# A change to a kernel

A Trainium2 kernel in raw Bass. Each change is traced through the code before it is run; then its result is given, and at the end why.

## The inputs

From the reference program:

~~~python
D_MODEL = 1024
BATCH = 1
SEQ = 256
DEPTH = 1
DEC_BATCH = 8
DEC_SEQ = 1
PAST_LEN = 1024
PAGE_SIZE = 128
GDN_HEADS = 8
GDN_DK = 128
GDN_DV = 128
CONV_WIDTH = 4
GDN_CHUNK = 64
GDN_QK_W = GDN_HEADS * GDN_DK
GDN_V_W = GDN_HEADS * GDN_DV
CONV_DIM = 2 * GDN_QK_W + GDN_V_W
MLA_HEADS = 8
Q_LORA = 512
KV_LORA = 512
QK_NOPE = 128
QK_ROPE = 64
V_HEAD = 128
MLA_V_W = MLA_HEADS * V_HEAD
ROPE_THETA = 10000.0
Q_BLOCK = 128
ATTN_SCALE = (QK_NOPE + QK_ROPE) ** -0.5
N_EXPERTS = 32
TOP_K = 4
D_EXPERT = 1024
SWIGLU_LIMIT = 7.0
SWIGLU_ALPHA = 1.702
EXPERT_BLOCK = 128
NORM_EPS = 1e-6
IN_SIZES = (CONV_DIM, GDN_V_W, GDN_HEADS, GDN_HEADS, Q_LORA, KV_LORA, QK_ROPE, D_MODEL, D_MODEL)
IN_COLS = CONV_DIM + GDN_V_W + 2 * GDN_HEADS + Q_LORA + KV_LORA + QK_ROPE + 2 * D_MODEL
kernel_name = 'hybrid_gdn_mla_moe_adaln_step'
~~~

The reference program's inputs, by name, type and shape:

~~~text
x_prompt: float32 [1, 256, 1024]
x_sample: float32 [8, 1, 1024]
c_prompt: float32 [1, 1024]
c_sample: float32 [8, 1024]
cache_kv: float32 [1, 80, 128, 512]
cache_pe: float32 [1, 80, 128, 64]
state_ssm: float32 [1, 8, 8, 128, 128]
state_conv: float32 [1, 8, 3, 3072]
page_table: int32 [8, 8]
norm_mix_w: float32 [1, 1024]
norm_ffn_w: float32 [1, 1024]
w_ada: float32 [1, 1024, 6144]
b_ada: float32 [1, 6144]
w_in: float32 [1, 1024, 7248]
conv_w: float32 [1, 3072, 4]
A_log: float32 [1, 8]
dt_bias: float32 [1, 8]
gdn_norm_w: float32 [1, 128]
w_o_gdn: float32 [1, 1024, 1024]
q_norm_w: float32 [1, 512]
kv_norm_w: float32 [1, 512]
w_uq: float32 [1, 512, 1536]
w_uk: float32 [1, 8, 512, 128]
w_uv: float32 [1, 8, 512, 128]
w_o_mla: float32 [1, 1024, 1024]
w_out: float32 [1, 1024, 1024]
w_router: float32 [1, 1024, 32]
b_router: float32 [1, 32]
w_gu: float32 [1, 32, 1024, 2048]
b_gu: float32 [1, 32, 2048]
w_dn: float32 [1, 32, 1024, 1024]
b_dn: float32 [1, 32, 1024]
w_ada_final: float32 [1024, 2048]
b_ada_final: float32 [2048]
norm_final_w: float32 [1024]
~~~

## The kernel

This version passes the check below. Parts that the changes do not touch are left out, as marked.

~~~python
from contextlib import ExitStack
import numpy as np
import concourse.bass as bass
from concourse import mybir
F32 = mybir.dt.float32
I32 = mybir.dt.int32
ALU = mybir.AluOpType
ACT = mybir.ActivationFunctionType
AX = mybir.AxisListType.X
AXY = mybir.AxisListType.XY
P = 128
D = 1024
KD = D // P
NPR = 256
NSA = 8
T = NPR + NSA
H = 8
CONVT = 3 * H
RING = 6
# ... lines 20 to 23 left out
ROPE = 64
# ... lines 25 to 31 left out
NX = NJ1 - NE
FAR = 1024.0
LEVELS = 7
QK_V = (slice(0, 2 * H), slice(2 * H, 3 * H))
MOD_PRE = 10
CUM = 320
LAT_BANKS = (6, 7, 2, 3, 6, 7, 4, 5)
L2_BANKS = (4, 5, 6, 7)
VALUE_BANKS = (2, 3, 0, 1)
# ... lines 41 to 48 stand in the diff
C_U = C_FIRST
C_STR, C_PERM = C_U + P, C_U + 2 * P
C_LEV = C_PERM + P
C_COS = C_LEV + LEVELS * P
C_SIN = C_COS + T
C_NEG = C_SIN + T
C_IOTA = C_NEG + 384
C_J = C_IOTA + SLOT
C_J64 = C_J + NJ1
# ... lines 58 to 63 left out
S_NMIX, S_NFFN, S_NFIN = 0, 8, 16
S_NQ, S_NKV, S_NGDN = 24, 28, 32
S_BADA = 33
S_ALOG = S_BADA + 64
# ... lines 68 to 70 left out
S_WSM = S_CW + CONVT * 4
WSM = 16 + ROPE + 32
S_CT = S_WSM + KD * WSM
NSMALL = S_CT + KD * 32
ADA, QKV, ADA2, SSM, ZZ, CQ, CKV, UQN, UQR, UV, UK, UKT = 0, 4, 10, 22, 24, 26, 27, 28, 29, 30, 31, 32
KV_AT = (UKT + 1, UKT + 7, UKT + 13, UKT + 19)
OG, GA, GB = KV_AT[0] + 4, KV_AT[1] + 4, KV_AT[2] + 4
UV2 = KV_AT[3] + 4
OM, WO = UV2 + 1, UV2 + 3
# ... lines 80 to 86 stand in the diff
def build_program(nc, t):
    ctx = ExitStack()
    with ctx:
        def sb(name, shape, dt=F32):
            return ctx.enter_context(nc.sbuf_tensor(name, shape, dt))
        def sem(name):
            return ctx.enter_context(nc.semaphore(name))
        ring = [sb(f"ring{i}", [P, CH]) for i in range(RING)]
        con = sb("con_sb", [P, NCONST])
        small = sb("small_sb", [P, NSMALL])
        xT = sb("xT_sb", [P, KD, T])
        hT = sb("hT", [P, KD, T])
        mod = sb("mod", [P, 64, 9])
        regA = sb("regA", [P, CONVT * T])
        regB = sb("regB", [P, H, T])
        samp = regB[:, 0:3, :].rearrange("p a b -> p (a b)")[:, 0:CONVT * 32].rearrange("p (m j b) -> p m j b", m=CONVT, j=4)
# ... lines 103 to 105 left out
        bank = [banks[:, i, :] for i in range(8)]
# ... lines 107 to 110 left out
        before = con[:, C_STR:C_STR + P]
# ... lines 112 to 115 left out
        cT = small[:, S_CT:S_CT + KD * 32].rearrange("p (k c) -> p k c", k=KD)
        wsm = small[:, S_WSM:S_WSM + KD * WSM].rearrange("p (k c) -> p k c", k=KD)
        convw = small[:, S_CW:S_CW + CONVT * 4].rearrange("p (m j) -> p m j", j=4)
        qkvT = regA[:, :].rearrange("p (m t) -> p m t", t=T)
        oG = regB
        def cut(reg, at, *shape):
# ... lines 122 to 124 left out
            v = reg[:, at:at + n]
# ... lines 126 to 134 left out
        rsb = cut(regC, 2900, 2, T)
        modA = cut(regC, 2300, KD, 9)
        convp = sb("convp", [P, CONVT, 3])
        smt = cut(regC, 2500, 2, CONVT, NSA)
# ... lines 139 to 162 left out
        blocks = ((slice(0, BL), slice(0, BL)), (slice(BL, P), slice(BL, P)))
# ... lines 164 to 236 left out
        ahead_half = hT[:, :, :].rearrange("p k t -> p (k t)")[:, 0:CH // 2]
# ... lines 238 to 244 left out
        x32 = cut(regC, 0, CONVT, 32)
# ... lines 246 to 256 left out
        slot_in = [sem(f"slot_in{i}") for i in range(RING)]
        dve_line = sem("dve_line")
        act_line = sem("act_line")
        root_ready = sem("root_ready")
# ... lines 261 to 263 left out
        mod_evac = sem("mod_evac")
        mod_row = sem("mod_row")
        mod_turned = sem("mod_turned")
        h_ready = sem("h_ready")
        proj_ready = sem("proj_ready")
# ... lines 269 to 282 left out
        def stage(name):
            if name not in names:
                names[name] = sem(name)
            return names[name]
        once_steps = {
            "pe_steps": ("ab_made", "cum_ready", "oss_turned", "kpe_ready", "kpe_turned", "qlat_ready", "ltok_ready", "os_ready", "shw_ready", "os_turned", "shl_ready", "logits", "cols", "lg_ready"),
            "act_steps": ("qk_sig", "v_sig", "x32_ready", "krow_copied", "kpe_copied", "osr_copied", "os_copied", "shrow_copied"),
            "dve_steps": ("upad_zero", "qk_silu", "v_silu", "cum_read", "kpe_rot", "shw_biased", "lT_copied", "sdiag_ready", "rsc_ready", "v8_ready", "e1h_ready", "m1_ready", "items_ready"),
            "pool_steps": ("x32_zero",),
        }
        def once(name):
            for line, steps in once_steps.items():
                if name in steps:
                    return stage(line), steps.index(name) + 1
        block = ctx.enter_context(nc.Block())
        used = {}
# ... lines 299 to 305 stand in the diff
            used[ZZ + i] = (stage("z_ready"), 4 * (i + 1))
        used[CQ] = (stage("lat_ready"), 4)
        used[CKV] = (stage("lat_ready"), 8)
        used[UQN] = (stage("q_ready"), 8)
        used[UQR] = (stage("q_ready"), 12)
        used[UK] = (stage("kn_ready"), 8)
        used[UV] = (stage("vt_ready"), 4)
        used[UKT] = once("qlat_ready")
        for b in range(NSA):
            used[kv_chunk(b, 0)] = (stage("st_ready"), b // 4 + 1)
            used[kv_chunk(b, 1)] = (stage("ol_ready"), b // 4 + 1)
        used[UV2] = once("os_ready")
        for i in range(2):
            used[OG + i] = (stage("out_ready"), 4 * (i + 1))
            used[GA + i] = (stage("out_ready"), 8 + 4 * (i + 1))
            used[GB + i] = (stage("out_ready"), 16 + 4 * (i + 1))
            used[OM + i] = (stage("out_ready"), 24 + 4 * (i + 1))
            used[WO + i] = (stage("out_ready"), 32 + 4 * (i + 1))
        arrive = {}
        count = [0] * RING
        for n in range(NCH):
            count[n % RING] += 16 * (PAGES if n in KV_OF else 1)
            arrive[n] = count[n % RING]
        moe_base = list(count)
        def weights(pe, n):
            pe.wait_ge(slot_in[n % RING], arrive[n])
            return ring[n % RING][:, :].rearrange("p (k c) -> p k c", c=512)
        pe_mm = nc.tensor.matmul
# ... lines 334 to 339 left out
        def chunk_k(n, m, k):
            return ring[n % RING][:, k * 512 + m * P:k * 512 + (m + 1) * P]
# ... lines 342 to 362 left out
        SROW = slice(64, 64 + NSA)
        GROW = slice(64, 64 + NSA + 1)
        tok_tiles = ((0, slice(0, P)), (1, slice(0, P)), (2, SROW))
# ... lines 366 to 381 left out
        def moe_loads(sp):
            def load(c, e):
                if c < 4:
                    src = wgu[bass.ds(e, 1), :, CH * c:CH * (c + 1)].rearrange("a p n -> p (a n)")
                    sp.dma_start(ring[c][:, :], src).then_inc(slot_in[c], 16)
                else:
                    src = wdn[bass.ds(e, 1), c - 4, :, :].rearrange("a p n -> p (a n)")
                    sp.dma_start(ring[c][:, :], src).then_inc(slot_in[c], 16)
            for c in range(RING):
                sp.wait_ge(*used[NCH - RING + c])
# ... lines 392 to 399 left out
            def later_chunks(j, e):
                for c in range(1, RING):
# ... lines 402 to 413 left out
            sp.dma_start(ring[1][:, CH // 2:CH], wgu[1, :, CH + CH // 2:2 * CH]).then_inc(slot_in[1], 16)
            for c in range(2, RING):
# ... lines 416 to 428 left out
        def moe_tensor(pe, more_gates, more_selections, more_products):
            def gather_tile(i, r, first):
                for y in range(2):
                    mm = pe_mm(bank[2][SLOT * y:SLOT * (y + 1), :], lhsT=self_[r, i, :],
                               rhs=h2tok[r, i, 4 * y:4 * y + 4, :].rearrange("p k c -> p (k c)"),
                               start=first, stop=(i == 1), skip_group_check=True)
                return mm
            def gather_prompt():
                for i in range(2):
                    mm = gather_tile(i, slice(0, P), False)
                mm.then_inc(gathered, 1)
            def turn_gathered(first, last):
                for q in range(first, last):
                    mm = pe.transpose(bank[3][:, P * q:P * (q + 1)], gtok[:, P * q:P * (q + 1)], ident)
                return mm
            def scatter(j):
                pe.wait_ge(ytok_copied, j + 1)
                pe.wait_ge(selT_copied, j + 1)
                for q in range(4):
# ... lines 448 to 450 left out
                    for y in range(2):
                        r = slice(SLOT * y, SLOT * (y + 1))
# ... lines 453 to 461 left out
            def item(j):
                pe.wait_ge(hg_ready, j + 1)
                for c in range(4):
                    if isinstance(j, int) and j == 1 and c == 0:
                        pe.wait_ge(inputs_in, 96)
                    elif isinstance(j, int) or c > 0:
                        pe.wait_ge(slot_in[c], j * 16 + (moe_base[c] + 16))
                    else:
                        pe.wait_ge(slot_in[c], j * 16 + moe_base[c])
                    for kk in range(2):
# ... lines 472 to 475 left out
                        for x in range(4):
                            mm = pe_mm(bank[x // 2][SLOT * (x % 2):SLOT * (x % 2 + 1), :],
                                       lhsT=hg[:, k % 4, SLOT * (k // 4):SLOT * (k // 4 + 1)],
                                       rhs=weights_k[:, HALF * x:HALF * (x + 1)],
                                       start=(k == 0), stop=False, skip_group_check=True)
# ... lines 481 to 490 left out
                for x in range(4):
                    u, y = x // 2, x % 2
                    mm = pe_mm(bank[u][SLOT * y:SLOT * (y + 1), :], lhsT=pick[NE * u:NE * (u + 1), :],
                               rhs=brow[NE * u:NE * (u + 1), HALF * y:HALF * (y + 1)], start=False, stop=True, skip_group_check=True)
# ... lines 495 to 511 left out
                for m in range(8):
                    c = 4 + m // 4
                    if m % 4 == 0:
                        pe.wait_ge(slot_in[c], j * 16 + (moe_base[c] + 16))
# ... lines 516 to 519 left out
                    for y in range(2):
                        mm = pe_mm(bank[5][SLOT * y:SLOT * (y + 1), :], lhsT=actT[:, m % 4, SLOT * (m // 4):SLOT * (m // 4 + 1)],
                                   rhs=ring[c][:, D * (m % 4) + HALF * y:D * (m % 4) + HALF * (y + 1)],
                                   start=(m == 0), stop=(m == 7), skip_group_check=True)
# ... lines 524 to 530 left out
            for q in range(4):
                if q == 3:
                    pe.wait_ge(stage("x2_ready"), 2)
                for y in range(2):
                    r = slice(SLOT * y, SLOT * (y + 1))
                    mm = pe_mm(bank[LAST_BANKS[q] + y][:, 0:T], lhsT=ytok[r, P * q:P * (q + 1)], rhs=selT[r, :], start=True, stop=True)
                mm.then_inc(scattered, 1)
        def moe_scalar(act):
# ... lines 539 to 543 left out
            def item(j):
                act.wait_ge(gmin_ready, j + 1)
                A(sgm[:, :], gmn[:, :], ACT.Sigmoid, scale=1.702).then_inc(sig_ready, 1)
# ... lines 547 to 560 left out
        def moe_vector(dve, further_blocks):
# ... lines 562 to 574 left out
            choose(slice(0, 1)).then_inc(sel_new, 1)
            further_blocks()
            def item(j):
# ... lines 578 to 586 left out
                for i, r in tok_tiles:
                    ins = V.tensor_scalar(selg[r, i, :, :], iota[r, :].unsqueeze(1).to_broadcast([r.stop - r.start, 2, SLOT]),
# ... lines 589 to 603 left out
        ssm_view = [ring[(SSM + i) % RING][:, :].rearrange("p (h b v) -> p h b v", h=4, b=NSA) for i in range(2)]
        @block.sync
        def _(sp):
            sp.dma_start(small[:, 0:S_WSM], t["small"][:, 0:S_WSM]).then_inc(inputs_in, 16)
            sp.dma_start(small[:, S_CT:NSMALL], t["small"][:, S_CT:NSMALL]).then_inc(inputs_in, 16)
            sp.dma_start(xT[:, :, :], t["xT"]).then_inc(inputs_in, 16)
            sp.dma_start(con[:, 0:C_FIRST], t["con"][:, 0:C_FIRST]).then_inc(inputs_in, 16)
            phys = {}
            def read_pages(samples):
                for b in samples:
                    phys[b] = [sp.value_load(pages_sb[0:1, b * PAGES + i:b * PAGES + i + 1], min_val=0, max_val=NPHYS - 1) for i in range(PAGES)]
            def load_rotary(b):
                if b >= 4:
                    sp.wait_ge(stage("pe_used"), b - 3)
                for i in range(PAGES):
# ... lines 619 to 627 stand in the diff
                if n == KV_AT[0]:
                    sp.wait_ge(stage("rest_in"), 48)
                    read_pages(range(4))
                elif n == OG + 1:
                    read_pages((4, 5))
                elif n == KV_AT[1]:
                    load_rotary(4)
                    load_rotary(5)
                elif n == GA:
                    read_pages((6, 7))
                elif n == KV_AT[2]:
                    load_rotary(6)
                    load_rotary(7)
                if n >= RING:
                    sp.wait_ge(*used[n - RING])
                    if SSM <= n - RING < SSM + 2:
                        sp.wait_ge(stage("oss_ready"), n - RING - SSM + 1)
                dst = ring[n % RING]
                if n in KV_OF:
# ... lines 647 to 650 left out
                        sp.wait_ge(stage("ssmp_stored"), 16)
                    for i in range(PAGES):
                        sp.dma_start(dst[:, 512 * i:512 * i + 512], src[bass.ds(phys[b][i], 1), :, :].rearrange("a p c -> p (a c)")
                                     ).then_inc(slot_in[n % RING], 16)
                    if what == 0 and b < 4:
                        load_rotary(b)
                elif n == UQR:
                    sp.dma_start(dst[:, 0:2048], t["wpre"][wp_index(n), :, 0:2048]).then_inc(slot_in[n % RING], 16)
# ... lines 659 to 669 stand in the diff
        def _(pe):
            pe.wait_ge(inputs_in, 64)
            pe.wait_ge(sq_ready, 1)
            for k in range(KD):
                mm = pe_mm(bank[4][:, 0:T], lhsT=ones, rhs=hT[:, k, :], start=(k == 0), stop=(k == KD - 1))
            mm.then_inc(ss_ready, 1)
            def idle_products(b, n):
                for i in range(n):
# ... lines 678 to 681 left out
            def modulate(i, b):
                n = ada_chunk(i)
                weights(pe, n)
                for k in range(KD):
                    for q in range(4):
                        mm = pe_mm(bank[b][32 * q:32 * q + 32, 0:P], lhsT=cT[:, k, :], rhs=chunk_k(n, q, k),
                                   start=(k == 0), stop=(k == KD - 1))
                mm.then_inc(mod_ready, 1)
# ... lines 690 to 723 stand in the diff
                        mm = pe.transpose(bank[6][0:b - a, 16 * i:16 * i + 16], rsb[0:2 * H, 1, a:b], ident[0:2 * H, 0:2 * H])
                    mm.then_inc(ab_ready, 1)
                if m == 2 * H + 4:
                    pe.wait_ge(l2sq, 2 * H)
                    for i in range(2 * H):
                        mm = pe_mm(group_sum(i, slice(0, NPR)), lhsT=row_sum(i // 4, 4), rhs=sqb[:, i, :], start=(i < 4), stop=(i >= 2 * H - 4),
                                   skip_group_check=True)
                    mm.then_inc(l2ss, 1)
                if m == 2 * H + 5:
                    pe.wait_ge(l2sq, 2 * H + 1)
                    for i in range(2 * H):
# ... lines 735 to 741 stand in the diff
                for k in range(KD):
                    mm = pe_mm(bank[m % 4][:, 0:T], lhsT=chunk_k(n, m % 4, k), rhs=hT[:, k, :],
                               start=(k == 0), stop=(k == KD - 1))
                mm.then_inc(proj_ready, 1)
            def spread(i):
                if i >= 4:
                    pe.wait_ge(l2done, i - 3)
                r = slice(32 * (i % 4), 32 * (i % 4) + 4)
                pe_mm(bank[L2_BANKS[i % 4]][:, 0:T], lhsT=ident[r, 32 * (i % 4) + i // 4:32 * (i % 4) + i // 4 + 1].to_broadcast([4, P]),
                      rhs=rsb[r, 0, :], start=True, stop=True).then_inc(l2ss, 1)
# ... lines 752 to 757 left out
            pe.wait_ge(proj_evac, CONVT)
            modulate(4, 0)
            modulate(5, 1)
            turn_mod(4, 2)
            spreads(4)
            pe.wait_ge(mod_row, 5)
            modulate(6, 0)
            turn_mod(5, 3)
            spreads(8)
            pe.wait_ge(mod_row, 6)
            modulate(7, 1)
            pe.wait_ge(mod_evac, 5)
            turn_mod(6, 2)
            spreads(12)
            pe.wait_ge(mod_row, 7)
            modulate(8, 0)
            pe.wait_ge(mod_evac, 6)
            turn_mod(7, 3)
# ... lines 776 to 782 left out
            pe.wait_ge(mod_row, 8)
            modulate(9, 1)
            pe.wait_ge(mod_evac, 7)
            turn_mod(8, 2)
            for c in range(2):
                tok = slice(c * P, (c + 1) * P)
                def products(g):
# ... lines 790 to 792 left out
                    if g == 1 and c == 0:
                        pe.wait_ge(mod_evac, MOD_PRE)
                    for i in range(4):
                        h = 4 * g + i
                        mm = pe_mm(bank[b0][:, i * P:(i + 1) * P], lhsT=g_tok[:, c, h:h + 1].to_broadcast([P, P]), rhs=upto, start=True, stop=True)
                    mm.then_inc(stage("gd_prod"), 1)
                    for i in range(4):
                        h = 4 * g + i
                        pe_mm(bank[b0 + 1][:, i * P:(i + 1) * P], lhsT=beta_tok[:, c, h:h + 1].to_broadcast([P, P]), rhs=ident, start=True, stop=True)
                    if g == 0 and c == 0:
                        pe.wait_ge(mod_evac, 8)
                        turn_mod(9, 3)
# ... lines 805 to 823 left out
                def block_products(out, left, right):
                    for i in range(4):
                        for rows, cols in blocks:
                            s = slice(i * BL, (i + 1) * BL)
# ... lines 828 to 833 left out
                for i in range(MOD_GDN):
                    modulate(first + i, 4 + i)
                for g in range(2):
                    turn_mod(first + g, 7, P * g)
# ... lines 838 to 840 left out
                turn_mod(first + 2, 7, P * 2)
                for lv in range(1, LEVELS - 1):
# ... lines 843 to 847 left out
                    for g in range(2):
# ... lines 849 to 856 left out
                        if lv == 1 and g == 1:
                            pe.wait_ge(mod_evac, first + MOD_GDN)
# ... lines 859 to 875 left out
                for g in range(2):
                    pe.wait_ge(stage("x_done"), updated(c, LEVELS - 1, 0, g))
                    for i in range(4):
                        s = slice(i * P, (i + 1) * P)
                        mm = pe_mm(bank[4 + g][:, s], lhsT=XTf[:, g, s], rhs=VB[:, g, s], start=True, stop=True)
                    if c == 1:
                        for i in range(4):
                            s = slice(i * P, (i + 1) * P)
# ... lines 884 to 961 left out
            for h in range(H):
                mm = pe_mm(bank[3][32 * (h % 4):32 * (h % 4) + 2, 0:T], lhsT=row_sum(h // 4, 2), rhs=oM[:, h, :], start=(h < 4), stop=(h >= 4),
                           skip_group_check=True)
# ... lines 965 to 1007 left out
            for m in range(12):
                n = UQN if m < 8 else UQR
                pe.wait_ge(slot_in[n % RING], arrive[n])
# ... lines 1011 to 1027 left out
            pe.wait_ge(slot_in[UV % RING], arrive[UV])
            wv = ring[UV % RING][:, :].rearrange("p (c n) -> p c n", c=LORA)
            for i in VALUE_BANKS:
# ... lines 1031 to 1033 left out
                if i == 2:
                    pe.wait_ge(root_ready, 5)
# ... lines 1036 to 1040 left out
            pe.wait_ge(slot_in[UK % RING], arrive[UK])
# ... lines 1042 to 1050 left out
            pe.wait_ge(slot_in[UKT % RING], arrive[UKT])
# ... lines 1052 to 1068 left out
            def new_scores(q):
                bs = range(4 * q, 4 * q + 4)
                for b in bs:
                    half = slice(ROPE * (b % 4 // 2), ROPE * (b % 4 // 2 + 1))
# ... lines 1073 to 1083 left out
            for h in range(H + 1):
                if h < H:
                    s = bank[h % 2]
                    pe.wait_ge(stage("kn_evac"), h + 1)
                    half = slice(64 * (h % 2), 64 * (h % 2) + 64)
# ... lines 1089 to 1093 left out
                    pe_mm(s[:, P:384], lhsT=qpeT[half, h // 2, P:NPR], rhs=kpeT[half, 0:NPR], start=False, stop=True).then_inc(stage("pa_scores"), 1)
# ... lines 1095 to 1123 left out
            def logits(y):
                pe.wait_ge(stage("normed"), NORM_STEPS + 1 + 4 * (y + 1))
# ... lines 1126 to 1157 left out
            for q in range(2):
# ... lines 1159 to 1162 left out
                for b in bs:
                    pe.wait_ge(slot_in[kv_chunk(b, 0) % RING], arrive[kv_chunk(b, 0)])
                for y in range(2):
                    for k in range(LORA):
                        for b in bs:
                            r = group_of(b, H)
                            kt = ring[kv_chunk(b, 0) % RING][:, :].rearrange("p (g c s) -> p g c s", g=PAGES, c=LORA)
                            mm = pe_mm(bank[y][r, :], lhsT=qlatT[:, k, b, :], rhs=kt[:, 4 * y:4 * y + 4, k, :],
                                       start=False, stop=(k == LORA - 1), skip_group_check=True)
# ... lines 1172 to 1181 left out
                for b in bs:
                    pe.wait_ge(slot_in[kv_chunk(b, 1) % RING], arrive[kv_chunk(b, 1)])
                for g in range(PAGES):
                    for b in bs:
                        r = slice(32 * (b % 4), 32 * (b % 4) + 32)
                        pe_mm(bank[6][r, :], lhsT=pT[:, g, r], rhs=ring[kv_chunk(b, 1) % RING][:, 512 * g:512 * (g + 1)],
                              start=(g == 0), stop=False, skip_group_check=True)
                for b in bs:
                    r = slice(32 * (b % 4), 32 * (b % 4) + 32)
                    mm = pe_mm(bank[6][r, :], lhsT=pT9[0:NSA, r], rhs=lat_tok[0:NSA, :], start=False, stop=True, skip_group_check=True)
# ... lines 1192 to 1200 left out
            pe.wait_ge(slot_in[UV2 % RING], arrive[UV2])
            pe.wait_ge(stage("ol_copied"), 2)
            wv2 = ring[UV2 % RING][:, :].rearrange("p (c n) -> p c n", c=LORA)
            for g in range(2):
                for k in range(LORA):
                    for j in range(4):
                        h = 4 * g + j
                        mm = pe_mm(bank[0][32 * j:32 * j + NSA, P * g:P * (g + 1)], lhsT=olat[:, k, h, :], rhs=wv2[:, k, h * P:(h + 1) * P],
                                   start=(k == 0), stop=(k == LORA - 1), skip_group_check=True)
            mm.then_inc(once("os_ready")[0], 1)
            for k in range(KD):
                pe_mm(bank[2][0:NSA + 1, 0:NE], lhsT=mod[:, 24 + k, :], rhs=wsm[:, k, 16 + ROPE:WSM], start=(k == 0), stop=(k == KD - 1))
            for k in range(KD):
                mm = pe_mm(bank[1 + 2 * (k // 4)][0:NSA + 1, P * (k % 4):P * (k % 4 + 1)], lhsT=mod[:, 24 + k, :], rhs=ident, start=True, stop=True)
# ... lines 1215 to 1222 left out
            def turn_early(i, ks):
                a, b = tiles[i]
                for k in ks:
                    mm = pe_mm(bank[turned[i, 0]][:, k * P:(k + 1) * P], lhsT=hT[:, k, a:b], rhs=ident, start=True, stop=True)
                return mm
            def turn_late(i):
                a, b = tiles[i]
                for k in range(4):
                    mm = pe.transpose(bank[turned[i, 1]][:, k * P:(k + 1) * P], hT[:, 4 + k, a:b], ident)
# ... lines 1232 to 1237 left out
            pe.wait_ge(root_ready, 6)
# ... lines 1239 to 1249 left out
            for y in range(2):
                b = (4, 7)[y]
                pe_mm(bank[b][GROW, :], lhsT=sdiag[0:NSA + 1, :], rhs=shrow[0:NSA + 1, 512 * y:512 * (y + 1)], start=True, stop=False,
                      skip_group_check=True)
                for k in range(4):
                    mm = pe_mm(bank[b][SROW, k * P:(k + 1) * P], lhsT=hT[:, 4 * y + k, NPR:T], rhs=ident, start=False, stop=True,
                               skip_group_check=True)
                mm.then_inc(stage("h2_turned"), 1)
            pe.wait_ge(stage("sel_ready"), 1)
            last = sel[0:NSA, 2, :]
# ... lines 1260 to 1269 left out
            pe_mm(bank[7][0:NE, 0:1], lhsT=last, rhs=ones[0:NSA, 0:1], start=False, stop=True).then_inc(stage("route"), 1)
            def more_gates():
                pe.wait_ge(stage("sel_ready"), 2)
                for i, (a, b) in enumerate(tiles):
                    pe.transpose(bank[6][0:NE, a:b], gate[0:b - a, i, :], ident[0:b - a, 0:b - a])
                    pe_mm(bank[6][SLOT:SLOT + NE, a:b], lhsT=gate[0:b - a, i, :], rhs=ident[0:b - a, 0:b - a], start=True, stop=True,
                          skip_group_check=True)
                pe_mm(bank[4][SROW, 0:NE], lhsT=ident[0:NSA, 0:NSA], rhs=gate[0:NSA, 2, :], start=True, stop=True).then_inc(stage("route"), 1)
            def more_selections():
# ... lines 1279 to 1285 left out
                pe_mm(bank[5][0:NE, NPR:T], lhsT=last, rhs=before[0:NSA, 0:NSA], start=False, stop=True).then_inc(stage("route"), 1)
# ... lines 1287 to 1306 left out
            mm.then_inc(ss_ready, 1)
        @block.scalar
        def _(act):
            line = [0]
            def link(ins):
                line[0] += 1
                ins.then_inc(act_line, 1)
                act.wait_ge(act_line, line[0])
# ... lines 1315 to 1324 stand in the diff
            act.wait_ge(*once("upad_zero"))
            root(rsb[:, 0, :], bank[4][:, 0:T], 1.0 / D).then_inc(root_ready, 1)
            def mod_rows(i, b):
                act.wait_ge(mod_ready, i + 1)
                if i >= 2:
# ... lines 1330 to 1339 stand in the diff
                A(smt[:, 1, r, :], smt[:, 0, r, :], ACT.Sigmoid).then_inc(once(("qk_sig", "v_sig")[part])[0], 1)
            act.wait_ge(stage("rest_in"), 48)
            for m in range(CONVT + 1):
                if m < CONVT:
                    act.wait_ge(proj_ready, m + 1)
                    if m >= 3:
                        act.wait_ge(conv_done, m - 2)
                    elif m == 0:
# ... lines 1348 to 1369 left out
                if m == 2 * H + 4:
                    act.wait_ge(l2ss, 2)
                    A(rsb[:, 0, :], bank[5][:, 0:T], ACT.Sqrt, scale=1.0, bias=con[:, C_EPS:C_EPS + 1]).then_inc(root_ready, 1)
            mod_rows(4, 0)
            sample_sigmoid(1)
            mod_rows(5, 1)
            link(A(gsc[:, 2, :, :], gsc[:, 1, :, :], ACT.Abs))
            link(A(gsc[:, 2, :, :], gsc[:, 2, :, :], ACT.Exp, scale=-1.0))
            link(A(gcol[:, 0, :], small[:, S_ALOG:S_ALOG + 8], ACT.Exp))
            mod_rows(6, 0)
            A(gsc[:, 2, :, :], gsc[:, 2, :, :], ACT.Ln, bias=1.0).then_inc(ab_act, 1)
            mod_rows(7, 1)
            mod_rows(8, 0)
            decays = [0]
            def decay(n):
                for i in range(decays[0], decays[0] + n):
                    g, r = i // 32, i % 32
                    if r == 0:
                        act.wait_ge(stage("egB_ready"), 1)
                        act.wait_ge(slot_in[(SSM + g) % RING], arrive[SSM + g])
                    S = ssm_view[g][:, r // NSA, r % NSA, :]
                    ins = A(S, S, ACT.Copy, scale=egB[:, i:i + 1])
# ... lines 1392 to 1399 left out
            def scaled_copy(out, b, columns):
                for i in range(4):
                    s = slice(i * P, (i + 1) * P)
                    ins = A(out[:, s], bank[b][:, s], ACT.Copy, scale=columns[:, i:i + 1])
# ... lines 1404 to 1406 left out
            mod_rows(9, 1)
            act.wait_ge(l2done, 2 * H)
            decay_columns(0)
            for c in range(2):
                for g in range(2):
                    b0 = 4 - 4 * g
                    act.wait_ge(stage("gd_prod"), 4 * c + 2 * g + 1)
                    for i in range(4):
                        s = slice(i * P, (i + 1) * P)
                        ins = A(LTm[:, g, s], bank[b0][:, s], ACT.Relu, scale=-1.0, bias=gcol[:, 0, 4 * g + i:4 * g + i + 1])
                    link(ins)
                    A(Aqk[:, g, :], LTm[:, g, :], ACT.Exp, scale=-1.0).then_inc(stage("dec_done"), 1)
                    if c == 1:
                        A(qg[:, g, :], bank[b0][:, :], ACT.Exp).then_inc(stage("eg_done"), 1)
                for i in range(MOD_GDN):
                    mod_rows(MOD_PRE + MOD_GDN * c + i, 4 + i)
# ... lines 1423 to 1426 left out
                for lv in range(1, LEVELS):
# ... lines 1428 to 1439 left out
                    elif lv in (3, 4):
# ... lines 1441 to 1462 left out
            def gate_z(first, last):
                for m in range(first, last):
# ... lines 1465 to 1473 left out
            A(ors[:, :], bank[3][:, 0:T], ACT.Sqrt, scale=1.0 / P, bias=con[:, C_EPS:C_EPS + 1]).then_inc(root_ready, 1)
# ... lines 1475 to 1480 left out
            def latent_root(w):
                act.wait_ge(stage("lss"), w + 1)
                root(mrs[:, w, :], bank[2 + w][:, 0:T], 1.0 / (LORA * P)).then_inc(root_ready, 1)
# ... lines 1484 to 1511 left out
            for h in range(H + 1):
# ... lines 1513 to 1518 left out
                if h < H:
# ... lines 1520 to 1523 left out
                    A(mp[h % 2][:, 0:P], msc[h % 2][:, 0:P], ACT.Exp, bias=st[:, 2:3], scale=SCALE, accum_out=st[:, 4:5])
                    A(mp[h % 2][:, P:384], msc[h % 2][:, P:384], ACT.Exp, bias=st[:, 3:4], scale=SCALE, accum_out=st[:, 5:6]).then_inc(stage("pa_exp"), 1)
# ... lines 1526 to 1541 left out
            def evacuate(first, last):
                for m in range(first, last):
# ... lines 1544 to 1547 left out
                    elif m < 16:
# ... lines 1549 to 1553 left out
            for q in range(2):
                act.wait_ge(stage("s_max"), q + 1)
                st = sstat[:, q, :]
                A(ps_[q][:, 1024:1032], ps_[q][:, 1024:1032], ACT.Exp, bias=st[:, 2:3], scale=SCALE, accum_out=st[:, 4:5])
                A(ps_[q][:, 0:1024].rearrange("p (y s) -> p y s", y=2), banks[:, 0:2, :], ACT.Exp, bias=st[:, 2:3], scale=SCALE,
# ... lines 1559 to 1586 left out
            root(mrs2[:, :], bank[6][:, 0:T], 1.0 / D).then_inc(root_ready, 1)
            act.wait_ge(stored, 64)
            act.wait_ge(*once("rsc_ready"))
            for n, (i, y, b, r, scale) in enumerate(((0, 0, 0, slice(0, P), 0), (1, 0, 1, slice(0, P), 1), (0, 1, 2, slice(0, P), 0),
                                                     (1, 1, 3, slice(0, P), 1), (2, 0, 4, GROW, 3), (2, 1, 7, GROW, 3))):
                act.wait_ge(stage("h2_turned"), n + 1)
                A(h2tok[r, i, :, 64 * y:64 * y + 64], bank[b][r, :].rearrange("p (x k) -> p k x", k=KD), ACT.Copy,
                  scale=rsc[r, scale:scale + 1]).then_inc(stage("h2_copied"), 1)
            act.wait_ge(*once("v8_ready"))
            for i in range(3):
                A(ex[:, i, :], lg[:, i, :], ACT.Exp, bias=rst[:, 0, i:i + 1]).then_inc(stage("route_exp"), 1)
# ... lines 1598 to 1605 left out
            root(mrs2[:, 0:NPR], bank[6][:, 0:NPR], 1.0 / D).then_inc(root_ready, 1)
            act.wait_ge(stage("normed"), FFN_STEPS + 2)
            root(mrs2[:, NPR:T], mrs2[:, NPR:T], 1.0 / D).then_inc(root_ready, 1)
            for m in range(KD):
                act.wait_ge(stage("normed"), FFN_STEPS + m + 3)
                A(yout[:, m, 0:NPR], yout[:, m, 0:NPR], ACT.Identity, bias=mod[:, 48 + m, 0:1]).then_inc(stage("modulated"), 1)
        @block.vector
        def _(dve):
            line = [0]
            V = nc.vector
            def link(ins):
                line[0] += 1
                ins.then_inc(dve_line, 1)
                dve.wait_ge(dve_line, line[0])
            def normalised(r, x, out, rs):
                dve.wait_ge(root_ready, (1, 6, 7)[r])
                link(V.reciprocal(rs, rs))
                for k in range(KD):
                    V.tensor_tensor(out[:, k, :], x[:, k, :], rs, ALU.mult).then_inc(stage("normed"), 1)
# ... lines 1625 to 1643 stand in the diff
            link(V.memset(rsb[:, :, :], 0.0))
# ... lines 1645 to 1660 stand in the diff
                for j in range(4):
                    dst = smt[:, 0, r, :] if j == 0 else smt[:, 1, r, :]
                    link(V.tensor_tensor(dst, samp[:, r, j, :], convw[:, r, j:j + 1].to_broadcast([P, n, NSA]), ALU.mult))
                    if j:
                        ins = V.tensor_tensor(smt[:, 0, r, :], smt[:, 0, r, :], smt[:, 1, r, :], ALU.add)
                        if j < 3:
                            link(ins)
                        else:
# ... lines 1669 to 1674 left out
            for m in range(CONVT + 1):
                if m < CONVT:
# ... lines 1677 to 1686 left out
                if m == 2:
                    dve.wait_ge(ab_ready, 1)
                    dve.wait_ge(dve_line, line[0])
                    for i, n in ((0, P), (1, P), (2, NSA)):
                        link(V.tensor_copy(gsc[0:n, 0, i, :], bank[6][0:n, 16 * i:16 * i + 8]))
                        ins = V.tensor_tensor(gsc[0:n, 1, i, :], bank[6][0:n, 16 * i + 8:16 * i + 16], small[0:n, S_DT:S_DT + 8], ALU.add)
# ... lines 1693 to 1700 left out
                if m == 2 * H + 5:
                    dve.wait_ge(root_ready, 2)
                    V.reciprocal(rsb[:, 0, :], rsb[:, 0, :]).then_inc(stage("l2_rs"), 1)
            sample_conv(1)
            for i in range(2 * H):
# ... lines 1706 to 1708 left out
                if i == 3:
                    sample_silu(1)
                    mod_bias(4, 2)
                if i == 11:
                    mod_bias(5, 3)
                if i == H - 1:
# ... lines 1715 to 1718 left out
                    V.scalar_tensor_tensor(g_tok[:, :, :], gsc[:, 1, :, :], -1.0, gcol[:, 0, :].unsqueeze(1).to_broadcast([P, 3, H]),
                                           ALU.mult, ALU.mult).then_inc(bg_done, 1)
                    dve.wait_ge(bg_done, 1)
                    V.tensor_tensor(bgm[0:NSA, :].rearrange("p (h b) -> p h b", h=H), ident[0:NSA, 0:NSA].unsqueeze(1).to_broadcast([NSA, H, NSA]),
                                    g_tok[0:NSA, 2, :].unsqueeze(2).to_broadcast([NSA, H, NSA]), ALU.mult).then_inc(stage("bgm_ready"), 1)
            mod_bias(6, 2)
            link(V.tensor_tensor(levels[:, 0:LEVELS - 1, 0:BL], levels[:, 0:LEVELS - 1, 0:BL], levels[:, 0:LEVELS - 1, BL:P], ALU.add))
            link(V.tensor_tensor(identc[:, :], ident[:, 0:BL], ident[:, BL:P], ALU.add))
            mod_bias(7, 3)
# ... lines 1728 to 1737 left out
            def half_row(v):
                return v.unsqueeze(1).to_broadcast([P, 4, BL])
            def col(v):
                return v.unsqueeze(2).to_broadcast([P, 4, P])
            def row(v):
                return v.unsqueeze(1).to_broadcast([P, 4, P])
# ... lines 1744 to 1747 left out
            mod_bias(8, 2)
            mod_bias(9, 3)
            for c in range(2):
                tok = slice(c * P, (c + 1) * P)
# ... lines 1752 to 1776 left out
                V.tensor_tensor(mod[:, 4 * first:4 * (first + MOD_GDN), :],
                                bank[7][:, 0:MOD_GDN * P].rearrange("p (m c) -> p m c", c=32)[:, :, 0:9],
                                small[:, S_BADA + 4 * first:S_BADA + 4 * (first + MOD_GDN)].unsqueeze(2).to_broadcast([P, 4 * MOD_GDN, 9]),
                                ALU.add).then_inc(mod_evac, MOD_GDN)
# ... lines 1781 to 1864 left out
            dve.wait_ge(root_ready, 3)
# ... lines 1866 to 1868 left out
            for h in range(H):
                dve.wait_ge(stage("on_spread"), h + 1)
                V.scalar_tensor_tensor(oG[:, h, :], oG[:, h, :], small[:, S_NGDN:S_NGDN + 1], bank[(0, 1, 4, 5)[h % 4]][:, 0:T], ALU.mult, ALU.mult).then_inc(stage("on_rs"), 1)
# ... lines 1872 to 1878 left out
            def normalise_latents(w):
                dve.wait_ge(root_ready, 4 + w)
                link(V.reciprocal(mrs[:, w, :], mrs[:, w, :]))
                for i in range(LORA):
                    v = (cqT, latT)[w][:, i, :]
                    nw = (S_NQ, S_NKV)[w] + i
# ... lines 1885 to 1936 left out
            V.tensor_tensor(shw[0:NSA + 1, :], bank[2][0:NSA + 1, 0:NE], small[0:NSA + 1, S_BR:S_BR + NE], ALU.add).then_inc(once("shw_biased")[0], 1)
# ... lines 1938 to 1957 left out
            for m in range(KD):
# ... lines 1959 to 1965 left out
                V.tensor_tensor(hT[:, m, NPR:T], xT[:, m, NPR:T], modA2[:, m, 1:9], ALU.mult).then_inc(stage("normed"), 1)
            dve.wait_ge(*once("logits"))
            V.tensor_copy(lT[:, :], bank[7][:, 0:T]).then_inc(once("lT_copied")[0], 1)
            dve.wait_ge(root_ready, 6)
# ... lines 1970 to 2004 left out
            def further_blocks():
# ... lines 2006 to 2010 left out
                V.tensor_tensor(gate[:, :, :], ex[:, :, :], rst[:, 3, :].unsqueeze(2).to_broadcast([P, 3, NE]), ALU.mult).then_inc(stage("sel_ready"), 1)
# ... lines 2012 to 2068 left out
            dve.wait_ge(stage("normed"), FFN_STEPS + 1)
            y_s = yout[:, :, NPR:T]
            dve.wait_ge(ss_ready, 3)
            V.tensor_reduce(mrs2[:, NPR:T], bank[7][:, 0:KD * NSA].rearrange("p (k b) -> p b k", k=KD), AX, ALU.add).then_inc(stage("normed"), 1)
            dve.wait_ge(root_ready, 7)
            link(V.reciprocal(mrs2[:, 0:NPR], mrs2[:, 0:NPR]))
            dve.wait_ge(root_ready, 8)
            link(V.reciprocal(mrs2[:, NPR:T], mrs2[:, NPR:T]))
            for m in range(KD):
                V.scalar_tensor_tensor(yout[:, m, 0:NPR], xT[:, m, 0:NPR], modA2[:, m, 0:1], mrs2[:, 0:NPR],
                                       ALU.mult, ALU.mult).then_inc(stage("normed"), 1)
# ... lines 2080 to 2083 left out
                if m == 2:
                    V.tensor_tensor(y_s, y_s, mod[:, 48:56, 1:9], ALU.add).then_inc(h_ready, 1)
        @block.gpsimd
        def _(pool):
            pool.wait_ge(h_ready, 1)
            pool.wait_ge(silu_done, CONVT)
            pool.wait_ge(*once("v_silu"))
            pool.wait_ge(proj_evac, CONVT)
# ... lines 2092 to 2097 left out
            for i in range(2):
                pool.wait_ge(stage("snew"), 4 * i + 4)
                pool.dma_start(t["o_ssms"][i, :, :], ring[(SSM + i) % RING][:, :]).then_inc(stage(f"ssm_stored{i}"), 16)
# ... lines 2101 to 2111 left out
def wp_index(n):
    if n < SSM:
        return n
    return n - 2 - sum(c < n for c in KV_OF)
def lay_out(i):
# ... lines 2117 to 2124 left out
    half = np.zeros((P, 2048), f)
# ... lines 2126 to 2128 left out
    wpre = np.concatenate([
# ... lines 2130 to 2166 left out
    small = np.empty((P, NSMALL), f)
# ... lines 2168 to 2227 left out
~~~

## The check

Each version is built for the chip and then run in the instruction-level simulator with its race detector on. The run must end, and the outputs must be finite and agree with the reference within bounds. A version can fail by a data race, a semaphore race, a deadlock, NaN or inf, wrong values, a read of memory that it has not written, or a refusal by the build. The simulator fills memory that was never written with NaN and refuses most reads of bytes that still belong to an earlier tile.

## Change 1, to the kernel above

~~~diff
--- before.py
+++ after.py
@@ -41,8 +41,10 @@
 MOD_GDN = 3
 DECAY_PARTS = ((0, 0, 0, 0, 5, 5, 12), (12, 0, 0, 5, 5, 5, 15))
 LX_BANK, P2_BANK, P3_BANK = 4, 6, 0
-ACT_K = 5
-NORM_STEPS = 1 + 2 * KD - ACT_K
+MIX_STEPS = 4
+NORM_STEPS = 15
+MOD_AT = (0, 2, 1, 3) + tuple(range(4, 16))
+EARLY = (0, 2, 4, 1, 3)
 FFN_STEPS = NORM_STEPS + 1 + KD
 C_ID, C_ONE, C_EPS = 0, 128, 256
 C_FIRST = C_EPS + 1
@@ -80,7 +82,11 @@
 NCH = WO + 2
 assert NCH % RING == 0
 def ada_chunk(i):
-    return ADA + i if i < 4 else ADA2 + i - 4
+    return (0, 1, 3, 4)[i] if i < 4 else ADA2 + i - 4
+def qkv_chunk(i):
+    return QKV + i if i else 2
+def source(n):
+    return EARLY[n] if n < len(EARLY) else n
 def kv_chunk(b, what):
     return KV_AT[2 * (b // 4) + what] + b % 4
 KV_OF = {kv_chunk(b, what): (b, what) for b in range(NSA) for what in range(2)}
@@ -299,7 +305,7 @@
         for i in range(16):
             used[ada_chunk(i)] = (mod_ready, i + 1)
         for i in range(6):
-            used[QKV + i] = (proj_ready, 4 * (i + 1))
+            used[qkv_chunk(i)] = (proj_ready, 4 * (i + 1))
         for i in range(2):
             used[SSM + i] = (stage(f"ssm_stored{i}"), 16)
         for i in range(2):
@@ -619,9 +625,8 @@
                     sp.dma_start(peT[b % 4][:, P * i:P * i + P], t["peT"][bass.ds(phys[b][i], 1), :, :].rearrange("a p c -> p (a c)")
                                  ).then_inc(stage(f"pe_in{b % 4}"), 16)
             for n in range(NCH):
-                if n == QKV:
+                if n == QKV + 1:
                     sp.dma_start(small[:, S_WSM:S_CT], t["small"][:, S_WSM:S_CT]).then_inc(stage("y_stored"), 16)
-                if n == QKV + 1:
                     sp.dma_start(con[:, C_FIRST:NCONST], t["con"][:, C_FIRST:NCONST]).then_inc(stage("rest_in"), 16)
                     sp.dma_start(samp[:, :, :, :], t["convT"]).then_inc(stage("rest_in"), 16)
                     sp.dma_start(pages_sb[:, :], t["pages"]).then_inc(stage("rest_in"), 16)
@@ -659,11 +664,11 @@
                 elif SSM <= n < SSM + 2:
                     sp.dma_start(dst[:, :], t["ssm"][n - SSM, :, :]).then_inc(slot_in[n % RING], 16)
                 else:
-                    sp.dma_start(dst[:, :], t["wpre"][wp_index(n), :, :]).then_inc(slot_in[n % RING], 16)
+                    sp.dma_start(dst[:, :], t["wpre"][wp_index(source(n)), :, :]).then_inc(slot_in[n % RING], 16)
             moe_loads(sp)
             sp.wait_ge(h_ready, 2)
             for first, last in ((0, 4), (4, 7), (7, KD)):
-                sp.wait_ge(stage("modulated"), ACT_K + last)
+                sp.wait_ge(stage("modulated"), MIX_STEPS + last)
                 sp.dma_start(t["o_y"][:, first:last, :], yout[:, first:last, :]).then_inc(stage("y_stored"), 16)
             sp.wait_ge(stage("y_stored"), 64)
         @block.tensor
@@ -690,34 +695,44 @@
             def turn_mod(i, b, at=0):
                 pe.wait_ge(mod_row, i + 1)
                 pe.transpose(bank[b][:, at:at + P], mrow[:, i % 2, :], ident).then_inc(mod_turned, 1)
-            for i in range(5):
-                if i < 4:
-                    if i >= 2:
-                        pe.wait_ge(mod_row, i - 1)
-                    modulate(i, i % 2)
-                if i >= 1:
-                    if i >= 3:
-                        pe.wait_ge(mod_evac, i - 2)
-                    turn_mod(i - 1, 2 + (i - 1) % 2)
+            def mixed(k):
+                if k % 4 < 2:
+                    pe.wait_ge(stage("modulated"), 2 * (k // 4) + k % 4 + 1)
+                    pe.wait_ge(stage("normed"), 10 + 4 * (k // 4))
+                elif k < 7:
+                    pe.wait_ge(stage("normed"), 9 + k)
+                else:
+                    pe.wait_ge(h_ready, 1)
+            def first_columns(ks):
+                weights(pe, qkv_chunk(0))
+                for k in ks:
+                    mixed(k)
+                    for m in range(4):
+                        mm = pe_mm(bank[m][:, 0:T], lhsT=chunk_k(qkv_chunk(0), m, k), rhs=hT[:, k, :], start=(k == 0), stop=(k == KD - 1))
+                        if k == KD - 1:
+                            mm.then_inc(proj_ready, 1)
+            def gate_rows(ks):
+                for k in ks:
+                    mm = pe_mm(bank[4][0:2 * H, 0:T], lhsT=wsm[:, k, 0:2 * H], rhs=hT[:, k, :], start=(k == 0), stop=(k == KD - 1))
+                return mm
+            for i in range(4):
+                if i >= 2:
+                    pe.wait_ge(mod_evac, i - 1)
+                modulate(i, 7 - i % 2)
+                turn_mod(i, 7 - i % 2, P)
+                if i == 1:
+                    first_columns(range(4))
+            pe.wait_ge(root_ready, 1)
+            pe.wait_ge(stage("y_stored"), 16)
+            gate_rows(range(4))
+            first_columns(range(4, KD))
+            gate_rows(range(4, KD)).then_inc(once("ab_made")[0], 1)
             def group_sum(i, cols):
                 return bank[5][32 * (i % 4):32 * (i % 4) + 4, cols]
             def row_sum(i, rows=2 * H):
                 return con[:, C_COL + 2 * H - 1 - i:C_COL + 2 * H - 1 - i + rows]
-            def small_projection(out, weights_of, r):
-                for k in range(KD):
-                    if k < ACT_K:
-                        pe.wait_ge(stage("modulated"), r * ACT_K + k + 1)
-                    else:
-                        pe.wait_ge(stage("normed"), r * NORM_STEPS + 1 + KD + k - ACT_K + 1)
-                    pe_mm(out[:, 0:NPR], lhsT=weights_of(k), rhs=hT[:, k, 0:NPR], start=(k == 0), stop=(k == KD - 1), skip_group_check=True)
-                pe.wait_ge(h_ready, r + 1)
-                for k in range(KD):
-                    mm = pe_mm(out[:, NPR:T], lhsT=weights_of(k), rhs=hT[:, k, NPR:T], start=(k == 0), stop=(k == KD - 1), skip_group_check=True)
-                return mm
-            pe.wait_ge(stage("y_stored"), 16)
-            small_projection(bank[7][0:2 * H, 0:T], lambda k: wsm[:, k, 0:2 * H], 0).then_inc(once("ab_made")[0], 1)
-            for m in range(CONVT):
-                if m == 1:
+            for m in range(4, CONVT):
+                if m == 5:
                     pe.wait_ge(stage("rest_in"), 48)
                     pe.wait_ge(stage("abT_copied"), 1)
                     for i, (a, b) in enumerate(((0, P), (P, NPR), (NPR, T))):
@@ -735,7 +750,7 @@
                         mm = pe_mm(group_sum(i, slice(NPR, T)), lhsT=row_sum(i // 4, 4), rhs=sq_s[:, i, :], start=(i < 4), stop=(i >= 2 * H - 4),
                                    skip_group_check=True)
                     mm.then_inc(l2ss, 1)
-                n = QKV + m // 4
+                n = qkv_chunk(m // 4)
                 weights(pe, n)
                 if m >= 4:
                     pe.wait_ge(proj_evac, m - 3)
@@ -1315,10 +1330,10 @@
             A = nc.scalar.activation
             act.wait_ge(inputs_in, 64)
             A(hT[:, :, :], xT[:, :, :], ACT.Square).then_inc(sq_ready, 1)
-            def modulate_prompt(r, out, sh, A9):
-                for k in range(ACT_K):
-                    act.wait_ge(stage("normed"), r * NORM_STEPS + 1 + (KD if r == 0 else k + 1))
-                    A(out[:, k, 0:NPR], out[:, k, 0:NPR], ACT.Identity, scale=A9[:, k, 0:1], bias=mod[:, sh + k, 0:1]).then_inc(stage("modulated"), 1)
+            def modulate_prompt(half):
+                act.wait_ge(stage("normed"), 9 + 4 * half)
+                for k in (4 * half, 4 * half + 1):
+                    A(hT[:, k, 0:NPR], hT[:, k, 0:NPR], ACT.Identity, scale=modA[:, k, 0:1], bias=mod[:, k, 0:1]).then_inc(stage("modulated"), 1)
             def root(out, sums, scale):
                 return A(out, sums, ACT.Sqrt, scale=scale, bias=con[:, C_EPS:C_EPS + 1])
             act.wait_ge(ss_ready, 1)
@@ -1330,10 +1345,11 @@
                     act.wait_ge(mod_turned, i - 1)
                 A(mrow[:, i % 2, :], bank[b][:, 0:P], ACT.Copy).then_inc(mod_row, 1)
             for i in range(4):
-                mod_rows(i, i % 2)
-            modulate_prompt(0, hT, 0, modA)
+                mod_rows(i, 7 - i % 2)
+                if i % 2:
+                    modulate_prompt(i // 2)
             act.wait_ge(*once("ab_made"))
-            A(rsb[0:2 * H, 1, :], bank[7][0:2 * H, 0:T], ACT.Copy).then_inc(stage("abT_copied"), 1)
+            A(rsb[0:2 * H, 1, :], bank[4][0:2 * H, 0:T], ACT.Copy).then_inc(stage("abT_copied"), 1)
             def sample_sigmoid(part):
                 act.wait_ge(stage("conv_s"), part + 1)
                 r = QK_V[part]
@@ -1625,19 +1641,17 @@
             def norm_scale(sc, nw, A9):
                 V.scalar_tensor_tensor(A9, mod[:, sc:sc + KD, :], 1.0, small[:, nw:nw + KD].unsqueeze(2).to_broadcast([P, KD, 9]),
                                        ALU.add, ALU.mult).then_inc(stage("normed"), 1)
-            def modulate_rest(r, out, sh, A9):
-                dve.wait_ge(stage("normed"), r * NORM_STEPS + 1 + KD)
-                for k in range(ACT_K, KD):
-                    V.tensor_scalar(out[:, k, 0:NPR], out[:, k, 0:NPR], A9[:, k, 0:1], mod[:, sh + k, 0:1], ALU.mult, ALU.add).then_inc(stage("normed"), 1)
-                link(V.tensor_tensor(out[:, :, NPR:T], out[:, :, NPR:T], A9[:, :, 1:9], ALU.mult))
-                dve.wait_ge(stage("normed"), (r + 1) * NORM_STEPS)
-                dve.wait_ge(stage("modulated"), (r + 1) * ACT_K)
-                V.tensor_tensor(out[:, :, NPR:T], out[:, :, NPR:T], mod[:, sh:sh + KD, 1:9], ALU.add).then_inc(h_ready, 1)
-                dve.wait_ge(h_ready, r + 1)
-            def norm_mod(r, x, out, sc, sh, nw, rs, A9):
-                norm_scale(sc, nw, A9)
-                normalised(r, x, out, rs)
-                modulate_rest(r, out, sh, A9)
+            def modulate_rest(half):
+                r = slice(4 * half, 4 * half + 4)
+                V.scalar_tensor_tensor(modA[:, r, :], mod[:, 8 + r.start:8 + r.stop, :], 1.0,
+                                       small[:, S_NMIX + r.start:S_NMIX + r.stop].unsqueeze(2).to_broadcast([P, 4, 9]),
+                                       ALU.add, ALU.mult).then_inc(stage("normed"), 1)
+                dve.wait_ge(stage("normed"), 9 + 4 * half)
+                link(V.tensor_tensor(hT[:, r, NPR:T], hT[:, r, NPR:T], modA[:, r, 1:9], ALU.mult))
+                V.tensor_tensor(hT[:, r, NPR:T], hT[:, r, NPR:T], mod[:, r, 1:9], ALU.add).then_inc(stage("normed"), 1)
+                for k in (r.start + 2, r.start + 3):
+                    V.tensor_scalar(hT[:, k, 0:NPR], hT[:, k, 0:NPR], modA[:, k, 0:1], mod[:, k, 0:1], ALU.mult, ALU.add
+                                    ).then_inc(h_ready if k == KD - 1 else stage("normed"), 1)
             dve.wait_ge(inputs_in, 64)
             link(V.memset(upad[:, :, 0:3], 0.0))
             link(V.memset(gsc[:, :, :, :], 0.0))
@@ -1645,16 +1659,18 @@
             V.memset(bank[5][:, 0:T], 0.0).then_inc(once("upad_zero")[0], 1)
             def mod_bias(i, b, at=0):
                 dve.wait_ge(mod_turned, i + 1)
-                V.tensor_tensor(mod[:, 4 * i:4 * i + 4, :], bank[b][:, at:at + P].rearrange("p (m c) -> p m c", c=32)[:, :, 0:9],
-                                small[:, S_BADA + 4 * i:S_BADA + 4 * i + 4].unsqueeze(2).to_broadcast([P, 4, 9]),
+                c = 4 * MOD_AT[i]
+                V.tensor_tensor(mod[:, c:c + 4, :], bank[b][:, at:at + P].rearrange("p (m c) -> p m c", c=32)[:, :, 0:9],
+                                small[:, S_BADA + c:S_BADA + c + 4].unsqueeze(2).to_broadcast([P, 4, 9]),
                                 ALU.add).then_inc(mod_evac, 1)
             dve.wait_ge(*once("upad_zero"))
             normalised(0, xT[:, :, :], hT[:, :, :], rsb[:, 0, :])
             for i in range(4):
-                mod_bias(i, 2 + i % 2)
-            dve.wait_ge(mod_evac, 4)
-            norm_scale(8, S_NMIX, modA[:, :, :])
-            modulate_rest(0, hT[:, :, :], 0, modA[:, :, :])
+                mod_bias(i, 7 - i % 2, P)
+                if i % 2:
+                    dve.wait_ge(mod_evac, i + 1)
+                    modulate_rest(i // 2)
+            dve.wait_ge(h_ready, 1)
             def sample_conv(part):
                 r = QK_V[part]
                 n = r.stop - r.start
~~~

### Trace

1. Hunks in order.
 - Constants: ACT_K goes; MIX_STEPS=4, NORM_STEPS=15, MOD_AT, EARLY are added.
 - `ada_chunk`, `qkv_chunk`, `source`: ring positions 0,1,3,4 hold modulation chunks and 2 the first QKV chunk.
 - `used` for QKV goes through `qkv_chunk`.
 - The `S_WSM` load moves to n=5, with the `rest_in` loads.
 - The weight load uses `source(n)`; the `modulated` wait before the output uses MIX_STEPS.
 - PE: the modulation prologue uses banks 7 and 6; the first projection is split in k (banks 0-3); the gate rows go to bank 4; the loop starts at m=4.
 - ACT: `modulate_prompt(half)`, `mod_rows` from banks 7/6, the `rsb` copy from bank 4.
 - DVE: `modulate_rest(half)`, `mod_bias` with MOD_AT.

2. Chunk map. Old positions 0-3 were ADA 0-3, 4 QKV0. Now `source` gives position 0→0, 1→2, 2→4, 3→1, 4→3. `ada_chunk(0..3)`=(0,1,3,4) thus holds ADA blocks 0,2,1,3, equal to MOD_AT[0:4]. `qkv_chunk(0)=2` holds source 4=QKV0, and `qkv_chunk(1)=5`=QKV+1. `wp_index(n)` is n below SSM. The weights agree with the mod columns: i=0 writes mod 0:4 (shift 0-3), i=1 mod 8:12 (scale 0-3), i=2 mod 4:8, i=3 mod 12:16.

3. Ring reuse. `used[n-6]`: n=6 waits mod_ready 1, n=7 mod_ready 2, n=8 proj_ready 4, n=9 mod_ready 3, n=10 mod_ready 4, n=11 proj_ready 8. Position 2's last reader is `first_columns`, k=7, where each m increments proj_ready; 4 arrives with the last. MATMULs complete in program order (the Trainium skill, TensorE page). SP waits at n=8 before loading 9 and 10; PE needs positions 0-5 only by then, and these are loaded unconditionally. The slot totals are unaltered. The `rest_in` loads go at n=5, with no wait ahead of them. This closes.

4. `y_stored`: the S_WSM load gives 16, three output stores give 48, total 64, unaltered. PE waits 16 before `gate_rows`. The rest of S_WSM's readers come later on PE.

5. DVE `normed` count. `normalised(0)` increments 8 times: 1..8. `modulate_rest(0)`: modA →9, sample add →10, k=2 →11, k=3 →12. Half 1: modA →13, sample add →14, k=4+2=6 →15, k=7 → h_ready 1. NORM_STEPS=15. Previously it was 1+16-5=12, holding 8 + 1 + 3 = 12. So the later users NORM_STEPS+1+... follow. Are the `mixed` thresholds right? k=0: modulated 1, normed 10; k=1: modulated 2, normed 10. k=2: 11; k=3: 12. k=4: modulated 3, normed 14; k=5: modulated 4, normed 14. k=6: 15. k=7: h_ready 1. All match.

6. Is each half ordered on DVE? `dve.wait_ge(stage("normed"), 9)` covers modA and all eight normalised rows; half 1 waits 13. The first op of half 0, modA from mod, follows `wait_ge(mod_evac, 2)`, covering `mod[8:12]`. The sample product is linked before the sample add. The add reads mod[:, 0:4], evacuated. The `tensor_scalar` on k touches columns 0:NPR, disjoint from the sample add. At half 1, all of `mod_evac` 4 is in hand. k=7 increments only h_ready, and the DVE waits for it; but does h_ready=1 imply earlier DVE writes? Consumers waiting only on h_ready include PE, which has waited the others. The Pool waits on h_ready 1, then on proj_evac. ACT's `modulate_prompt` is consumed through `modulated`.

7. ACT `modulate_prompt(half)` waits normed 9 or 13. Reading modA and mod is safe: normed 9 follows mod_evac 2 on DVE. Rows 0,1 / 4,5 on ACT, 2,3 / 6,7 on DVE; disjoint. `modulated` reaches 4 = MIX_STEPS. Later prompt uses `"modulated"` with MIX_STEPS+last; the printed increments in the final loop are KD. The earlier code had ACT_K=5 then ACT_K+last, so the same form holds, provided no left-out line uses ACT_K; such a use would be an unseen NameError, not to be guessed.

8. PE prologue banks. `modulate(i, 7-i%2)`: bank 7 for i=0,2 and 6 for 1,3, columns 0:128. `turn_mod(i, same bank, P)` writes columns 128:256 after mod_row i+1, meaning ACT has read the rows. For i=2 in bank 7: `mod_evac` ≥1 shows DVE has read the turned block of i=0. For i=3: mod_evac 2. Does PE write bank 7 while DVE/ACT reads it? Modulate i=2 waits mod_evac 1, so both reads of bank 7 are over. A start flag clears bits, not data, and nothing is accumulating there. This closes.
 mrow: `mod_rows(i)` for i≥2 waits mod_turned i-1, as before.

9. Deadlock test of the prologue. PE: modulate 0, wait mod_row 1, turn 0, modulate 1, turn 1, first_columns(0..3): weights position 2, then normed 10-12 and modulated 2. DVE: `mod_bias(0)`, `mod_bias(1)`, mod_evac 2, modulate_rest(0) after normed 9 by itself. ACT: mod_rows 0, 1, modulate_prompt(0). No dependency on PE's later work. Then i=2: mod_evac 1 held; i=3 likewise. `normalised(0)` waits root_ready 1, from ACT after `upad_zero`, ahead of mod_rows. Closes.

10. Bank 4: it held the sum of squares, read by the root in ACT; PE waits root_ready 1 before `gate_rows`. Who else uses bank 4 until the copy? The copy to `rsb[0:16, 1, :]` waits `ab_made`, and PE's next wait on `abT_copied` is at m=5. `idle_products` lines are left out; their bank cannot be read. Bank 5 was memset by DVE; `l2ss` uses it. Bank 6's ab transposes at m=5 write bank 6: its previous reader is `mod_bias(3)`, bank 6 columns 128:256, and PE has reached there after h_ready 1, following mod_evac 4 on DVE. Bank 7 likewise.

11. Accumulation across split groups: banks 0-3 each hold one group, opened at k=0, paused after k=3 while banks 6, 7 and 4 are written; start flags clear their own bank only (the Trainium skill, PSUM page). `gate_rows` in bank 4 is split likewise with only first_columns between. Bank 4's 16 rows, quadrant 0, one group of 264 columns. Closes.

12. Does moving the ab transposes to m=5 starve a reader? DVE at its m==2 waits `ab_ready` 1, after the DVE conv of m=0, 1 and 2. PE m=5 waits proj_evac 2 and abT_copied; m=4 waits proj_evac 1. ACT's evacuation of m has its own wait, for m≥3, on conv_done m-2; ahead of the evacuations of m=0 and m=1 there is no wait on conv_done. So proj_evac 2 arrives without DVE passing m=2. But at m=5 the ab block precedes `proj_evac` 2 anyway, needing only rest_in and abT_copied. ACT copies abT before its loop. Closes.

13. Race on `hT`: Square wrote it first; PE ss_ready, then root, then DVE normalises, as before. PE's gate_rows(range(4)) reads after first_columns(range(4)) had its waits; gate_rows(4..) after first_columns(4..). Samples of `hT` k 4-7: normed 14. modA's two halves: disjoint slices; `modA` shares regC at 2300 with size 72, and rsb at 2900, unaltered.

14. `norm_scale` and `normalised` remain defined; the second-round `modulate_prompt`/`modulate_rest` callers: old form took r, but the visible FFN code writes its own lines, and FFN_STEPS=NORM_STEPS+1+KD keeps its form. `mod_bias(4..)` with MOD_AT[i]=i. A left-out call such as `idle_products(b, n)` in the prologue stays unseen.

15. Weighing. The riskiest new access is PE reading `hT` rows half by half; `mixed` waits the exact counts 10-12, 14, 15 and h_ready, with `modulated` for ACT's rows. Bank 4's reuse is covered by `pe.wait_ge(root_ready, 1)`. No fault is found on the printed lines; the forecast is a pass.

Verdict before the run: it passes the check (chance of passing: 83 in 100).

### Result

The version passed the check. It also gave the right result on a Trainium2 chip.

## Why change 1 passed

A near version deadlocked:

~~~text
DeadlockException: Deadlock detected!
simulate(): machine quiescent with 53 timeline(s) still parked — deadlock:
  core 0 I-1844: parked on SemWait { wait: SyncWait { sync_type: semaphore, id: 173, ant_name: Some("normed"), wait_mode: sem_ge_imm, wait_value: Some(16), wait_reg: None }, receive_overhead_ns: 29 }
  core 0 I-5331: parked on SemWait { wait: SyncWait { sync_type: semaphore, id: 138, ant_name: Some("pe_steps"), wait_mode: sem_ge_imm, wait_value: Some(1), wait_reg: None }, receive_overhead_ns: 8 }
[cut]
~~~

From that version to this one:

~~~diff
--- before.py
+++ after.py
@@ -701,5 +701,5 @@
                     pe.wait_ge(stage("normed"), 10 + 4 * (k // 4))
                 elif k < 7:
-                    pe.wait_ge(stage("normed"), 9 + k + k // 4)
+                    pe.wait_ge(stage("normed"), 9 + k)
                 else:
                     pe.wait_ge(h_ready, 1)
~~~

The riskiest place is the wait of `mixed(6)`, because in each half `normed` counts `modA`, the sample add and only the Vector engine's own rows, so the offset from k stays 9 in both halves. `normalised(0, ...)` makes 1 to 8. Half 0 makes 9 (`modA`), 10 (sample add), 11 (k=2) and 12 (k=3). Half 1 makes 13, 14 and 15 (k=6); k=7 increments `h_ready` instead. `pe.wait_ge(stage("normed"), 9 + k)` thus gives 11, 12 and 15, exactly when those rows are written.

In the near version, `9 + k + k // 4` leaves k=2 and k=3 at 11 and 12 but makes k=6 ask for 16. The message shows that wait: `normed`, `wait_value: Some(16)`. The second line, a wait for `pe_steps` at 1, fits `ab_made`, index 0 of that list: the scalar engine awaits it, and the tensor engine would signal it only after `first_columns(range(4, KD))`. The message does not name engines, so this pairing is likely. With `NORM_STEPS = 15`, the first round ends at 15, and the deadlock shows that no sixteenth increment came while this wait was held.

The deciding rule comes from the code: a wait value must be reached by increments that do not depend on the waiter's later work, behind that wait. The version passed in the simulator and gave the right result on the chip.

The trace in hindsight. Step 5 decided it: it counted 8, then 9 to 12, then 13 to 15, and set each wait of `mixed` beside its producer, k=6 at 15 included. Step 9 cleared the first half of the prologue of a cycle, and step 10 closed the reuse of bank 4 with `pe.wait_ge(root_ready, 1)`. 

Steps 7 (no other use of ACT_K), 10 and 14 (`idle_products`), 12 (the vector and scalar loop bodies) and 14 (callers of the old helpers) rested partly on left-out lines. The build and the pass settle that no missing name or deadlock arises there in this run.

To carry over. When a change regroups the steps that increment one semaphore and sends the last increment to another, number every increment in program order and compare each wait value with its producer's number, the last trips first.
